# A change to a kernel

A Trainium2 kernel in raw Bass. Each change is traced through the code before it is run; then its result is given, and at the end why.

## The inputs

From the reference program:

~~~python
D_MODEL = 1024
BATCH = 1
SEQ = 512
DEPTH = 1
DEC_BATCH = 1
DEC_SEQ = 64
PAST_LEN = 512
CHUNK = 64
N_META = 16
QBLOCK = 128
EPS = 1e-6
D_SSM = 2 * D_MODEL
SSM_HEAD_DIM = 64
SSM_HEADS = D_SSM // SSM_HEAD_DIM
SSM_GROUPS = 8
SSM_HPG = SSM_HEADS // SSM_GROUPS
D_STATE = 128
CONV_W = 4
D_CONV = D_SSM + 2 * SSM_GROUPS * D_STATE
ATTN_HEADS = 16
ATTN_HEAD_DIM = 64
D_ATTN = ATTN_HEADS * ATTN_HEAD_DIM
D_FF = 2816
OFF_XBC = D_SSM
OFF_DT = OFF_XBC + D_CONV
OFF_Q = OFF_DT + SSM_HEADS
OFF_K = OFF_Q + D_ATTN
OFF_V = OFF_K + D_ATTN
OFF_F = OFF_V + D_ATTN
OFF_GS = OFF_F + ATTN_HEADS
OFF_GA = OFF_GS + D_MODEL
D_IN_PROJ = OFF_GA + D_MODEL
kernel_name = 'fox_ssd_gated_hybrid_stream'
~~~

The reference program's inputs, by name, type and shape:

~~~text
x_prompt: float32 [1, 512, 1024]
x_sample: float32 [1, 64, 1024]
cache_k: float32 [1, 1, 512, 16, 64]
cache_v: float32 [1, 1, 512, 16, 64]
cache_logf: float32 [1, 1, 512, 16]
state_ssm: float32 [1, 1, 32, 64, 128]
state_conv: float32 [1, 1, 3, 4096]
meta_tokens: float32 [16, 1024]
norm_ffn1: float32 [1, 1024]
ffn1_w_in: float32 [1, 1024, 5632]
ffn1_w_out: float32 [1, 2816, 1024]
norm_mix: float32 [1, 1024]
w_in: float32 [1, 1024, 11312]
conv_w: float32 [1, 4, 4096]
conv_b: float32 [1, 4096]
dt_bias: float32 [1, 32]
a_log: float32 [1, 32]
d_skip: float32 [1, 32]
f_bias: float32 [1, 16]
ssm_norm: float32 [1, 2048]
w_br_ssm: float32 [1, 2048, 1024]
w_br_attn: float32 [1, 1024, 1024]
w_out: float32 [1, 1024, 1024]
norm_ffn2: float32 [1, 1024]
ffn2_w_in: float32 [1, 1024, 5632]
ffn2_w_out: float32 [1, 2816, 1024]
norm_final: float32 [1024]
~~~

## The kernel

This version passes the check below. Parts that the changes do not touch are left out, as marked.

~~~python
from contextlib import ExitStack, contextmanager
import concourse.bass as bass
from concourse import mybir
F32 = mybir.dt.float32
F32R = mybir.dt.float32r
BF16 = mybir.dt.bfloat16
ALU = mybir.AluOpType
ACT = mybir.ActivationFunctionType
AX = mybir.AxisListType
P = 128
D = 1024
SAMPLE = 64
META = 16
SEQ = 512
PROMPT = META + SEQ
TOK = SAMPLE + PROMPT
PAST = 512
KT = D // P
# ... lines 19 to 21 left out
SSM_HEADS = 32
# ... lines 23 to 28 left out
OFF_Q = OFF_DT + SSM_HEADS
OFF_K = OFF_Q + D
OFF_V = OFF_K + D
OFF_F = OFF_V + D
OFF_GS = OFF_F + HEADS
OFF_GA = OFF_GS + D
# ... lines 35 to 38 left out
TILES = 5
# ... lines 40 to 42 left out
PC_CONVW, PC_CONVB, PC_NORM, PC_SSMN, PC_STATE, PC_END = 0, 128, 160, 192, 208, 304
# ... lines 44 to 51 left out
DENSE = TOK - META
DENSE_ROWS = [128, 128, 128, 128, DENSE - 512]
# ... lines 54 to 59 left out
    def up(self, k=1):
        self.n += k
        return self()
# ... lines 63 to 82 left out
PRIMED = 2
# ... lines 84 to 88 left out
OUTS = {"z": TILES, "v": TILES, "x": 2, "bc": 2, "q0": 1, "q1": 1, "k": 2, "gate": 2}
# ... lines 90 to 93 left out
JOBS = 4 * TILES
# ... lines 95 to 102 left out
QUARTERS = {1: [(0, 0), (0, 2), (0, 3), (0, 5)], 2: [(0, 2), (0, 5), (1, 0), (1, 2)], TILES: [(0, 2), (1, 2), (2, 2), (3, 2)]}
# ... lines 104 to 129 left out
def ssd_window(duos, g):
    before = {6: [("rows", 1, 0)] * (g == 0)}
    within = {
        0: some(conv_steps(g, 2, 0, (None, None, None, 1, 3, 6)) + conv_steps(g, 3, 0, (7, 10, 14, 18, 22, None))) + ((20, ("prep", g)),),
        1: some(conv_steps(g, 3, 0, (None,) * 5 + (6,))) + ((12, ("cst", g)), ),
        2: ((6, ("s1", g, 0)), (16, ("s1b", g, 0))),
        3: ((0, ("s1", g, 1)), (3, ("s2", g, 0)), (16, ("s1b", g, 1))),
        4: ((0, ("s1", g, 2)), (2, ("s2q", g, 0)), (3, ("s2", g, 1)), (16, ("s1b", g, 2)), (23, ("s2q", g, 1))),
# ... lines 138 to 144 stand in the diff
        within[6] += conv_steps(1, 0, 0, (9, 11, 13, 16, 18, 20))
        within[7] += conv_steps(1, 1, 0, (6, 10, 12, 14, 16, 20))
        within[8] += some(conv_steps(1, 2, 0, (6, 10, 16, None, None, None)))
    order = []
    for at, piece in enumerate(pieces(duos)):
# ... lines 150 to 163 left out
    at = [step[1:3] for step in order].index((0, 2))
# ... lines 165 to 167 left out
    for at, piece in enumerate(pieces(range(DUOS, DUOS + GATE_DUOS))):
# ... lines 169 to 203 left out
def lin_bank(n, t, first=False):
    if first and n == 0:
# ... lines 206 to 214 left out
    before = PAST if t == 0 else t * P - SAMPLE
    return before, before + ROWS[t]
def key_blocks(t):
    return TILES if t == 0 else t + 1
def fox_ssd_hybrid_kernel(nc, x_prompt, x_sample, cache_k, cache_v, cache_logf, state_ssm, state_conv,
                          meta_tokens, norm_ffn1, ffn1_w_in, ffn1_w_out, norm_mix, w_in, conv_w, conv_b,
                          dt_bias, a_log, d_skip, f_bias, ssm_norm, w_br_ssm, w_br_attn, w_out, norm_ffn2,
# ... lines 222 to 225 left out
    with ctx:
        def sb(name, shape, dt=F32, scope=ctx):
            return scope.enter_context(nc.sbuf_tensor(name, shape, dt))
        def sem(name):
            return ctx.enter_context(nc.semaphore(name))
# ... lines 231 to 233 left out
        acs_rows = nc.dram_tensor("acs_rows", [SSM_HEADS, TOK], F32).ap()
# ... lines 235 to 242 left out
        ones = sb("ones", [P, P])
# ... lines 244 to 248 left out
        dsk = sb("dsk", [P, SSM_HEADS])
        tokt = sb("tokt", [P, TILES, P])
        scanm = sb("scanm", [48, TOK])
        epsb = sb("epsb", [P, 1])
        rcol = sb("rcol", [P, 16])
        ps = ctx.enter_context(nc.psum_tensor("ps", [P, 8 * BANK], F32))
        passed, met = sem("passed"), sem("met")
        def bank(b, n, rows=P, at=0):
            return ps[0:rows, b * BANK + at:b * BANK + at + n]
# ... lines 258 to 265 left out
        FFN_BUFFERS = {"h": ([P, KT], F32), "xbh": ([P, KT], F32R), "xbl": ([P, KT], F32R),
                       "act": ([P], F32), "full": ([P, 2], F32), "rs": ([P], F32), "ss": ([P], F32)}
        def ffn_buffers(scope, tag, names, tok):
            return {n: sb(n + tag, FFN_BUFFERS[n][0] + [tok], FFN_BUFFERS[n][1], scope) for n in names}
        with ExitStack() as s:
            F1 = ffn_buffers(s, "1", ("h", "xbh", "xbl", "act", "rs", "full", "ss"), TOK)
            xin = sb("xin", [P, TILES, D], F32, s)
            prow = sb("prow", [P, 3, P], F32, s)
        with ExitStack() as s:
# ... lines 275 to 287 left out
            lft = sb("lft", [P, TILES, 64], F32, s)
        with ExitStack() as s:
# ... lines 290 to 293 left out
            vt = sb("vt", [P, TILES, 256], F32, s)
# ... lines 295 to 297 left out
            dec = sb("dec", [P, 4, TILES], F32, s)
# ... lines 299 to 301 left out
            zs = sb("zs", [P, 2, TILES, 256], F32, s)
# ... lines 303 to 306 left out
            with ExitStack() as g:
# ... lines 308 to 316 left out
                yg = sb("yg", [P, TILES, 256], F32, g)
# ... lines 318 to 324 left out
            with ExitStack() as g:
                bias = sb("bias", [P, 2, PAST + P + PROMPT], F32, g)
                p0 = sb("p0", [P, PAST + P], F32, g)
                pp = sb("pp", [P, 2, TOK], F32, g)
                pt = sb("pt", [P, 2, TILES * P], F32, g)
                kcr = pt[:, :, :].rearrange("p a b -> p (a b)")[:, 0:PAST * 2].rearrange("p (a c) -> p a c", a=4)
                otok = sb("otok", [P, TILES, 256], F32, g)
                ktok = sb("ktok", [P, TILES, 256], F32, g)
# ... lines 333 to 339 left out
            xul = sb("xul", [P, KT, TOK], F32R, s)
        with ExitStack() as s:
            G2 = ffn_buffers(s, "2", ("xbh", "full", "act", "rs", "ss"), DENSE)
            sb("gates_behind_heads", [P, 1178], F32, s)
            gates = sb("gates", [P, 2 * KT, DENSE], F32, s)
# ... lines 345 to 351 stand in the diff
        cleared = sem("cleared")
        lin_out, act_free, dve_free = sem("lin_out"), sem("act_free"), sem("dve_free")
        gated, full_ready, xhi_ready, x_ready = sem("gated"), sem("full_ready"), sem("xhi_ready"), sem("x_ready")
        sq_ready, sq_used, ss_ready, ss_summed = sem("sq_ready"), sem("sq_used"), sem("ss_ready"), sem("ss_summed")
        root_ready, rs_ready, a_ready, sc_ready = sem("root_ready"), sem("rs_ready"), sem("a_ready"), sem("sc_ready")
        hi_part = sem("hi_part")
        rsb_T, rsb_ready = sem("rsb_T"), sem("rsb_ready")
        h_out, h_back = sem("h_out"), [sem("h_back%d" % n) for n in range(KT // 2)]
        dch, ach, gch = sem("dch"), sem("ach"), sem("gch")
        t_pool, t_dve, t_act, t_pe, t_in, t_out = (sem("t_" + n) for n in ("pool", "dve", "act", "pe", "in", "out"))
        heads_left, ssd_left = sem("heads_left"), sem("ssd_left")
        z_used, hist_ready = sem("z_used"), sem("hist_ready")
        tap0_ready, taps_done, tanh_ready, cv_done = sem("tap0_ready"), sem("taps_done"), sem("tanh_ready"), sem("cv_done")
        brow_in, sraw_in, sraw_T, sini_ready = sem("brow_in"), sem("sraw_in"), sem("sraw_T"), sem("sini_ready")
        dec_ready, cst_T, cst_ready, cst_out = sem("dec_ready"), sem("cst_T"), sem("cst_ready"), sem("cst_out")
        xb_T, xb_ready, cb_ready, cbm_ready = sem("xb_T"), sem("xb_ready"), sem("cb_ready"), sem("cbm_ready")
        seg_ready, e_ready, m_ready, xd_ready = sem("seg_ready"), sem("e_ready"), sem("m_ready"), sem("xd_ready")
        st_ready, s_ready, yo_ready, yd_ready = sem("st_ready"), sem("s_ready"), sem("yo_ready"), sem("yd_ready")
        y_used, yg_ready, sq_done, rv_ready = sem("y_used"), sem("yg_ready"), sem("sq_done"), sem("rv_ready")
        rt_ready, yn_ready, yT_T, yT_ready, yT_out = (sem(n) for n in ("rt_ready", "yn_ready", "yT_T", "yT_ready", "yT_out"))
        st_sample = sem("st_sample")
        sf_T, sto_ready, sto_out = sem("sf_T"), sem("sto_ready"), sem("sto_out")
        kc_in, vc_in, kc_T, kc_ready = sem("kc_in"), sem("vc_in"), sem("kc_T"), sem("kc_ready")
        ktok_T, ktok_ready, k_out, v_out = sem("ktok_T"), sem("ktok_ready"), sem("k_out"), sem("v_out")
        bias_in = [sem("bias_in0"), sem("bias_in1")]
        qk_ready, s_free, p_ready, p_T = (sem(n) for n in ("qk_ready", "s_free", "p_ready", "p_T"))
        pt_ready, pv_ready, o_ready, pz_ready = sem("pt_ready"), sem("pv_ready"), sem("o_ready"), sem("pz_ready")
        o_T, oT_ready, oT_out = sem("o_T"), sem("oT_ready"), sem("oT_out")
        stage_in = [sem("stage_in0"), sem("stage_in1")]
        fin_T, fin_ready, y_out = sem("fin_T"), sem("fin_ready"), sem("y_out")
        def rows_of(w):
            return w[0].rearrange("(k p) n -> p k n", p=P)
        win1, wout1, winp = rows_of(ffn1_w_in), rows_of(ffn1_w_out), rows_of(w_in)
# ... lines 385 to 396 left out
        def _(sp):
            st = Stream()
            def load(slot, parts):
                sp.wait_ge(split_done, st.duo(PRIMED - 1))
                for dst, src in parts:
                    sp.dma_start(dst, src).then_inc(raw_ready[slot], 16)
                st.duo.up()
                st.uses[slot].up()
            def r(slot, k0, k1, c0, c1):
                return raw[:, slot, k0:k1, c0:c1]
            def wide(s, w, c):
                load(s, [(r(s, 0, 4, 0, 256), w[:, 0:4, bass.ds(c, 256)]),
                         (r(s, 4, KT, 0, 256), w[:, 4:KT, bass.ds(c, 256)])])
# ... lines 410 to 426 stand in the diff
                if n >= DUOS:
                    i, n = i + 1, n - DUOS
                kind, s, g = MID[n], MID_SLOT[n], n // 3
                if kind == "z":
                    wide(s, winp, i * 512 + g * 256)
# ... lines 432 to 447 left out
            def load_bias(i, hh):
                b, hd = hh % 2, i * 4 + hh
                for q in range(2):
                    sp.dma_start(bias[64 * q:64 * q + 64, b, 0:PAST + P],
                                 bias0_rows[bass.ds(hd, 1), q, :].to_broadcast([64, PAST + P])).then_inc(bias_in[b], 16)
                sp.dma_start(bias[:, b, PAST + P:], biasp_rows[bass.ds(hd, 1), :].to_broadcast([P, PROMPT]))\
                    .then_inc(bias_in[b], 16)
            def store_rows(to_sample, to_prompt, c, src, s):
                to_s = to_sample[0, 0].rearrange("t h d -> t (h d)")[:, bass.ds(c, 256)]
                to_p = to_prompt[0, 0].rearrange("t h d -> t (h d)")[:, bass.ds(c, 256)]
                sp.dma_start(to_s, src[0:64, 0, :]).then_inc(s, 16)
                sp.dma_start(to_p[0:64], src[64:128, 0, :]).then_inc(s, 16)
                sp.dma_start(to_p[64:448].rearrange("(t p) c -> p t c", p=P), src[:, 1:4, :]).then_inc(s, 16)
                sp.dma_start(to_p[448:528], src[0:80, 4, :]).then_inc(s, 16)
            def mid(now, steps):
                for step in flat(steps):
# ... lines 464 to 492 left out
                    elif kind == "cst":
                        sp.wait_ge(cst_ready, i * 2 + (PRIMED + g + 1))
                        for k, dst in enumerate((conv_sample[0, 0], conv_prompt[0, 0])):
                            for c0, n, off in ((0, 256, i * 512 + 256 * g), (256, P, i * 256 + (D_SSM + P * g)),
                                               (384, P, i * 256 + (D_SSM + D + P * g))):
                                sp.dma_start(dst[:, bass.ds(off, n)], cst[:, k, c0:c0 + n]).then_inc(cst_out, 16)
                    elif kind == "s4":
# ... lines 500 to 503 left out
                        for k, dst in enumerate((ssm_sample, ssm_prompt)):
                            sp.dma_start(state_rows(dst, i * 2 + g), sto[:, 2 * k:2 * k + 2, :]).then_inc(sto_out, 16)
# ... lines 506 to 534 left out
                mid(i, LOOP_STEPS)
            mid(3, LAST_STEPS)
            load_late(GATE_DUOS + 3)
            for w in (wbs[:, 0:KT], wbs[:, KT:2 * KT], wo):
                with looped(sp, 2, st.all(), [2, 1, 1, 0, 0, 0]) as i:
# ... lines 540 to 553 stand in the diff
            def link(ins):
                ins.then_inc(gch, 1)
                pool.wait_ge(gch, chain.up())
# ... lines 557 to 570 stand in the diff
            link(pool.memset(negmask[:, :, :], 0.0))
            link(pool.affine_select(out=negmask[:, :, :], in_=negmask[:, :, :], compare_op=ALU.is_ge,
                                    fill=-NEG, base=0, pattern=[[0, 2], [-1, P]], channel_multiplier=1))
            link(pool.memset(negmask[0:64, 0, 64:80], 0.0))
            link(pool.memset(mask01[:, :, :], 1.0))
# ... lines 576 to 582 left out
            pool.wait_ge(dve_free, PRIMED + 3 * KT)
            pool.dma_start(h_spill, F1["h"][:, :, :].rearrange("p k t -> p (k t)")).then_inc(h_out, 16)
            for dst, src in ((clf[:, :, :], cache_logf[0, 0].rearrange("(a p) h -> p a h", p=P)),
# ... lines 586 to 588 left out
                pool.dma_start(dst, src).then_inc(t_in, 16)
# ... lines 590 to 595 left out
            def split_quarter(slot, c, cols, other):
# ... lines 597 to 606 left out
                k = slice(2 * c, 2 * c + 2)
# ... lines 608 to 611 left out
            def mid(now, steps):
                for step in flat(steps):
# ... lines 614 to 635 left out
                    elif kind == "s1":
# ... lines 637 to 642 left out
                        for dst, src in ((xd, tokt[0:m, t, bass.ds(hs + 32, 4)]), (xdd, tokt[0:m, t, bass.ds(hs + 64, 4)]),
                                         (xsk, dsk[0:m, bass.ds(hs, 4)])):
                            last = pool.tensor_tensor(dst[0:m, b, :].rearrange("p (h c) -> p h c", h=4), xv,
                                                      src.unsqueeze(2).to_broadcast([m, 4, HD]), ALU.mult)
# ... lines 647 to 651 left out
                    elif kind == "stage":
                        pool.wait_ge(heads_left, 4 + g)
                        settle()
                        k0, k1 = ((0, 3), (3, KT))[g]
                        to = 0
                        for c0, c1 in KEPT:
# ... lines 658 to 663 stand in the diff
            link(pool.memset(qz[:, :, :], 0.0))
            for i in range(3):
                mid(i, LOOP_STEPS)
            mid(3, LAST_STEPS)
            n = X_MIX + KT
            for src, t0 in ((os_spill, 0), (os_spill, KT)):
                with looped(pool, 4, [], []) as i:
                    for b in range(2):
# ... lines 672 to 674 left out
                        for c0, c1 in KEPT:
                            pool.dma_start(G2["full"][:, b, to:to + c1 - c0],
                                           src[bass.ds(i * 2 + (t0 + b), 1), :, c0:c1].rearrange("o p t -> p (o t)"))\
# ... lines 678 to 687 left out
        def _(act):
            st = Stream()
            chain, full, roots, scaled = Count(), Count(), Count(), Count()
# ... lines 691 to 700 left out
            def split_quarter(slot, c, free_at, cols):
# ... lines 702 to 704 left out
                k = slice(2 * c, 2 * c + 2)
# ... lines 706 to 710 left out
            def square(m):
                if m >= 3:
                    act.wait_ge(sq_used, roots.n * (KT - 1) + m - 2)
                dst = G["ss"][:, :] if m == 0 else G["full"][:, m % 2, :]
                act.activation(dst, G["h"][:, m, :], ACT.Square).then_inc(sq_ready, 1)
            def root(b):
                act.wait_ge(ss_summed, roots.up())
                act.activation(in_quarters(G["rs"][:, :]), spare(b, half), ACT.Sqrt, scale=1.0 / D, bias=epsb[:, 0:1])\
                    .then_inc(root_ready, 1)
            def upper_g(dst, m, which, src):
                act.activation(dst[:, m, 0:2 * half], src, ACT.Copy, scale=par[:, PC_NORM + KT * which + m:PC_NORM + KT * which + m + 1])\
                    .then_inc(xhi_ready, 1)
            def ffn(slots, hh, b, last=False):
                def gate_duo(i, n):
                    st.out.up(2)
                    act.wait_ge(a_ready, full(PRIMED + 1))
                    act.activation(G["act"][:, :], G["act"][:, :], ACT.Silu).then_inc(gated, 1)
                    act.wait_ge(full_ready, full(PRIMED + 1))
                    act.activation(hh[:, bass.ds(i * 2 + n, 1), 0:2 * half], G["full"][:, n:n + 1, :], ACT.Copy).then_inc(xhi_ready, 1)
                    full.up()
                for t0, nt in THIRDS:
                    if t0 == 0:
                        split(1 - slots[0], st.out())
# ... lines 734 to 739 left out
                        split(slots[0], st.out(2))
# ... lines 741 to 745 left out
                    with looped(act, nt // 2 - (t0 == 0), st.all() + [full], [2, 1, 1, 4, 0, 0, 2]) as i:
                        for n, s in enumerate(slots):
                            if t0 == 0:
                                split(slots[1 - n] if n else slots[1], st.out())
# ... lines 750 to 752 left out
                            gate_duo(i + (t0 == 0), n)
                    if t0 + nt < FF // P:
                        with looped(act, 2, st.all(), [2, 1, 1, 4, 0, 0]) as i:
                            for s in slots:
# ... lines 757 to 759 left out
                    else:
                        for n, s in enumerate(slots * 2):
# ... lines 762 to 764 left out
                            for u in range(2):
                                st.out.up()
                                m = 2 * n + u
                                act.wait_ge(dve_free, PRIMED + st.dve(2 * KT + m + 1))
                                if not last:
                                    upper_g(xuh, m, NORM_MIX, G["h"][:, m, :])
                                square(m)
                        st.dve.up(3 * KT)
            G = F1
            for dst, src in (
                    (prow[:, 0, :], conv_w[0].rearrange("j (t c) -> (j t) c", c=P)),
                    (prow[0:32, 1, :], conv_b[0].rearrange("(t c) -> t c", c=P)),
                    (prow[32:40, 1, :], norm_ffn1[0].rearrange("(t c) -> t c", c=P)),
                    (prow[40:48, 1, :], norm_mix[0].rearrange("(t c) -> t c", c=P)),
# ... lines 779 to 787 stand in the diff
            act.activation(wh[:, 0], raw[:, 0], ACT.Copy).then_inc(hi_ready, 1)
            act.wait_ge(par_T, 1)
            act.activation(par[:, :], bank(3, PC_END), ACT.Copy).then_inc(par_ready, 1)
            act.wait_ge(par_ready, 1)
            act.mul(parh[:, :], par[:, 0:PC_NORM], 0.5).then_inc(par_ready, 1)
            for f in range(KT):
                act.wait_ge(lin_out, f + 1)
                upper_g(xah, f, NORM_FFN1, bank(4 + 2 * (f % 2), TOK))
                act.activation(G["h"][:, f, :], bank(4 + 2 * (f % 2), TOK), ACT.Copy).then_inc(act_free, 1)
            act.wait_ge(act_free, KT)
            ffn((0, 1), F1["xbh"], 0)
            split(1, st.out())
            st.duo.up()
            act.wait_ge(ss_summed, roots.up())
            act.activation(rcol[:, 0:4], bank(7, 4, at=504), ACT.Sqrt, scale=1.0 / D, bias=epsb[:, 0:1])
            act.activation(rcol[0:80, 4:5], bank(7, 1, 80, at=508), ACT.Sqrt, scale=1.0 / D, bias=epsb[0:80, 0:1]).then_inc(root_ready, 1)
# ... lines 804 to 808 left out
            def stage(i, n):
                k = n - 1
                if 0 <= k < JOBS:
# ... lines 812 to 816 left out
                    act.activation(pt[:, k % 2, :].rearrange("p (b q) -> p b q", b=TILES)[:, 0:nb, 0:m],
                                   bank(6, TILES * P).rearrange("p (b q) -> p b q", b=TILES)[:, 0:nb, 0:m],
                                   ACT.Copy).then_inc(pt_ready, 1)
                if n < JOBS:
# ... lines 821 to 825 left out
                    act.activation(scores(t), scores(t), ACT.Exp, scale=-1.0, bias=mx[0:m, n % 4:n % 4 + 1],
                                   accum_out=rsum[0:m, n % 4:n % 4 + 1]).then_inc(p_ready, 1)
            def mid(now, steps):
                for step in flat(steps):
# ... lines 830 to 834 left out
                    elif kind == "lin":
# ... lines 836 to 839 left out
                        if k == "z":
                            zb = (g + t) % 2
                            act.wait_ge(z_used, i * 10 + (PRIMED + 5 * g + t - 1))
                            if steps is FIRST_STEPS:
                                act.wait_ge(rs_ready, roots())
                                act.activation(zt[0:m, zb, :], bank(b, 256, m), ACT.Tanh, scale=rcol[0:m, 8 + t:9 + t])
                                act.activation(zr[0:m, zb, :], bank(b, 256, m), ACT.Copy, scale=rcol[0:m, t:t + 1]).then_inc(act_free, 1)
                            else:
                                act.activation(zt[0:m, zb, :], bank(b, 256, m), ACT.Tanh, scale=0.5)
# ... lines 849 to 859 left out
                        elif k in ("q0", "q1"):
                            p = int(k == "q1")
                            act.activation(in_halves(qz[0:HD, 2 * p, :]), halves(b)[0:HD], ACT.Copy, scale=-SCALE)
                            act.activation(in_halves(qz[HD:P, 2 * p + 1, :]), halves(b)[HD:P], ACT.Copy, scale=-SCALE).then_inc(act_free, 1)
                        elif k == "gate":
                            out = gates[:, 2 * (n - DUOS) + t, :]
                            act.activation(out[:, 0:SAMPLE], bank(b, SAMPLE), ACT.Tanh, scale=0.5)
                            act.activation(out[:, SAMPLE:HALF - META], bank(b, HALF - SAMPLE - META, at=SAMPLE + META), ACT.Tanh, scale=0.5)
                            act.activation(out[:, HALF - META:], bank(b + 1, HALF), ACT.Tanh, scale=0.5).then_inc(act_free, 1)
# ... lines 869 to 879 left out
                    elif kind == "t1a":
# ... lines 881 to 883 left out
                        act.activation(tb[:, :], tb[:, :], ACT.Ln, bias=ones[0:48, 0:1]).then_inc(t_act, 1)
# ... lines 885 to 888 left out
                    elif kind == "t4":
                        act.wait_ge(t_pe, 2)
                        tk = bank(6, TILES * P).rearrange("p (t c) -> p t c", t=TILES)
                        act.activation(tokt[:, 0:4, :], tk[:, 0:4, :], ACT.Copy)
                        act.activation(tokt[0:80, 4, :], tk[0:80, 4, :], ACT.Copy)
                        lt = bank(4, TILES * 64).rearrange("p (t c) -> p t c", t=TILES)
# ... lines 895 to 905 left out
                    elif kind == "tap0":
# ... lines 907 to 911 left out
                        act.activation(cvt[:, j % 2, :], xp[:, j, 0:CO], ACT.Identity, scale=parh[:, bass.ds(col, 1)],
                                       bias=parh[:, bass.ds(col + PC_CONVB, 1)]).then_inc(tap0_ready, 1)
# ... lines 914 to 939 left out
                    elif kind == "s3a":
                        act.wait_ge(rv_ready, i * 2 + (g + 1))
                        act.activation(ssq[:, 0:4], ssq[:, 0:4], ACT.Sqrt)
                        act.activation(ssq[0:80, 4:5], ssq[0:80, 4:5], ACT.Sqrt).then_inc(rt_ready, 1)
                    elif kind == "s3":
                        for j, b in enumerate((6, 4)):
# ... lines 946 to 948 left out
                            act.activation(yT[:, j, :], bank(b, TOK), ACT.Copy,
                                           scale=par[:, bass.ds(i * 4 + (PC_SSMN + 2 * g + j), 1)]).then_inc(yT_ready, 1)
                    elif kind == "s4":
# ... lines 952 to 955 left out
                    elif kind == "enter":
                        act.wait_ge(ssd_left, i + 1)
                        for n in range(3):
                            act.wait_ge(ktok_T, i * 3 + (n + 1))
                            m, t1 = ROWS[2 * n], min(2 * n + 2, TILES)
# ... lines 961 to 979 left out
            G, half = G2, DENSE // 2
            stage = [Count(1), Count(1)]
            def x_upper(dst, k, b):
# ... lines 983 to 985 left out
                act.activation(dst[:, bass.ds(k, 1), 0:2 * half], G["full"][:, b:b + 1, :], ACT.Copy).then_inc(xhi_ready, 1)
            for part, dst in enumerate((xah, G["xbh"], xah)):
                act.wait_ge(lin_out, st.out())
                loads = part < 2
                with looped(act, 2, st.all() + stage, [2, 1, 1, 4, 0, 4] + [2 * loads, 2 * loads]) as i:
                    for n, s in enumerate((1, 0)):
                        split(1 - s, st.out())
                        st.duo.up()
                        for u in range(2):
# ... lines 995 to 997 left out
                            if loads:
                                x_upper(dst, m, u)
                            else:
                                act.wait_ge(dve_free, PRIMED + st.dve())
                                act.activation(dst[:, bass.ds(m, 1), 0:2 * half], G["h"][:, bass.ds(m, 1), :], ACT.Copy).then_inc(xhi_ready, 1)
            for n, s in enumerate((1, 0, 1, 0)):
                split(1 - s, st.out())
                st.duo.up()
                for u in range(2):
                    st.out.up()
                    st.dve.up()
                    m = 2 * n + u
                    act.wait_ge(dve_free, PRIMED + st.dve())
                    upper_g(G["xbh"], m, NORM_FFN2, G["h"][:, m, :])
                    square(m)
            ffn((1, 0), xah, 4, last=True)
            act.wait_ge(ss_summed, roots.up())
            act.activation(rcol[:, 0:4], bank(7, 4, at=504), ACT.Sqrt, scale=1.0 / D, bias=epsb[:, 0:1])
            act.activation(rcol[0:64, 4:5], bank(7, 1, 64, at=508), ACT.Sqrt, scale=1.0 / D, bias=epsb[0:64, 0:1]).then_inc(root_ready, 1)
            for f in range(KT):
                act.wait_ge(dve_free, PRIMED + 7 * KT + 2 * KT + f + 1)
                if f >= 2:
                    act.wait_ge(fin_T, PRIMED + f - 1)
                act.activation(G["full"][:, f % 2, :], G["h"][:, f, :], ACT.Copy,
                               scale=par[:, PC_NORM + KT * NORM_FINAL + f:PC_NORM + KT * NORM_FINAL + f + 1]).then_inc(sc_ready, 1)
        @block.vector
        def _(dve):
            st = Stream()
            chain, full, xhi, nsplit = Count(), Count(), Count(), Count()
            half = HALF
            for s in (split_done, dve_free, a_ready, full_ready, taps_done, cv_done, seg_ready, cbm_ready, m_ready, s_ready, y_used, yg_ready, s_free):
# ... lines 1029 to 1036 left out
            def x_lower(dst, k, src, hi):
                dve.wait_ge(xhi_ready, xhi.up())
                dve.tensor_tensor(dst[:, bass.ds(k, 1), 0:2 * half], src, hi[:, bass.ds(k, 1), 0:2 * half].bitcast(F32), ALU.subtract)\
                    .then_inc(x_ready, 1)
            def lower_g(dst, hi, m, which):
                dve.wait_ge(xhi_ready, xhi.up())
                dve.scalar_tensor_tensor(out=dst[:, m, 0:2 * half], in0=G["h"][:, m, :],
                                         scalar=par[:, PC_NORM + KT * which + m:PC_NORM + KT * which + m + 1],
                                         in1=hi[:, m, 0:2 * half].bitcast(F32), op0=ALU.mult, op1=ALU.subtract).then_inc(x_ready, 1)
            def gather(m):
# ... lines 1047 to 1049 left out
                if m > 1:
                    dve.wait_ge(sq_used, roots.n * (KT - 1) + m - 1)
                ins = dve.tensor_tensor(G["ss"][:, :], G["ss"][:, :], G["full"][:, m % 2, :], ALU.add)
                ins.then_inc(sq_used, 1)
                if m == KT - 1:
                    dve.wait_ge(sq_used, roots.n * (KT - 1) + m)
                    dve.sem_inc(ss_ready, 1)
            def inverse():
                dve.wait_ge(root_ready, roots.up())
                dve.reciprocal(G["rs"][:, :], G["rs"][:, :]).then_inc(rs_ready, 1)
                dve.wait_ge(rs_ready, roots())
            def add_to_h(m, b, again):
                dve.wait_ge(lin_out, st.out.up())
                if again:
                    dve.wait_ge(dve_free, st.dve(PRIMED + 1 - KT))
                hm = in_halves(G["h"][:, bass.ds(m, 1), :].rearrange("p o t -> p (o t)"))
                dve.scalar_tensor_tensor(out=hm, in0=halves(b, half=half), scalar=0.5, in1=hm, op0=ALU.mult, op1=ALU.add)\
                    .then_inc(dve_free, 1)
                st.dve.up()
            def ffn(slots, hh, hl, last=False):
                def gate_duo(i, n):
                    rs = in_halves(G["rs"][:, :])
                    dve.wait_ge(lin_out, st.out.up())
                    dve.tensor_tensor(in_halves(G["act"][:, :]), halves(4 * n, half=half), rs, ALU.mult).then_inc(a_ready, 1)
                    dve.wait_ge(lin_out, st.out.up())
                    link(dve.tensor_tensor(in_halves(G["full"][:, n, :]), halves(4 * n + 2, half=half), rs, ALU.mult))
                    dve.wait_ge(gated, hid.up())
                    dve.tensor_tensor(G["full"][:, n, :], G["full"][:, n, :], G["act"][:, :], ALU.mult).then_inc(full_ready, 1)
                    full.up()
                    dve.wait_ge(full_ready, full(PRIMED))
                    x_lower(hl, i * 2 + n, G["full"][:, n:n + 1, :], hh)
# ... lines 1081 to 1084 left out
                for t0, nt in THIRDS:
                    if t0 == 0:
                        next_split(1 - slots[0])
# ... lines 1088 to 1090 left out
                        next_split(slots[0])
# ... lines 1092 to 1094 left out
                    with looped(dve, nt // 2 - (t0 == 0), st.all() + [full, xhi, nsplit, hid, chain], [2, 1, 1, 4, 0, 0, 2, 2, 2, 2, 2]) as i:
                        for n, s in enumerate(slots):
                            next_split((slots[1 - n] if n else slots[1]) if t0 == 0 else 1 - s)
                            gate_duo(i + (t0 == 0), n)
                    if t0 + nt < FF // P:
                        with looped(dve, 2, st.all() + [nsplit], [2, 1, 1, 4, 0, 4, 2]) as i:
                            for n, s in enumerate(slots):
                                next_split(1 - s)
                                for u in range(2):
                                    add_to_h(i * 4 + (2 * n + u), 2 * (2 * n + u), t0 > 0)
                        continue
                    for n, s in enumerate(slots * 2):
# ... lines 1107 to 1115 left out
                    if not last:
                        dve.wait_ge(dve_free, st.dve(PRIMED))
                        lower_g(xul, xuh, KT - 1, NORM_MIX)
                    gather(KT - 1)
            roots, hid, squares, hparts = Count(), Count(), Count(), Count()
            dve.wait_ge(consts, 2)
            G = F1
# ... lines 1123 to 1127 left out
            ffn((0, 1), F1["xbh"], F1["xbl"])
# ... lines 1129 to 1131 left out
            dve.wait_ge(root_ready, roots.up())
            dve.reciprocal(rcol[:, 0:4], rcol[:, 0:4])
            link(dve.reciprocal(rcol[0:80, 4:5], rcol[0:80, 4:5]))
            dve.tensor_scalar(rcol[:, 8:12], rcol[:, 0:4], 0.5, None, ALU.mult)
            dve.tensor_scalar(rcol[0:80, 12:13], rcol[0:80, 4:5], 0.5, None, ALU.mult).then_inc(rs_ready, 1)
# ... lines 1137 to 1160 left out
            def mid(now, steps):
                for step in flat(steps):
# ... lines 1163 to 1257 left out
                    elif kind == "s1b":
# ... lines 1259 to 1265 left out
                        dve.tensor_tensor(mb[0:m, tau % 2, :, 0:m], eb[0:m, :, 0:m],
                                          cbm[0:m, 0:m].unsqueeze(1).to_broadcast([m, 4, m]), ALU.mult).then_inc(m_ready, 1)
# ... lines 1268 to 1326 left out
            G = G2
            dve.wait_ge(split_done, PRIMED + SPLITS_MIX + 4 * DUOS + GATE_DUOS)
            dve.wait_ge(act_free, KT + 1 + 4 * MID_OUTS + GATE_OUTS)
            for part, (hi, lo) in enumerate(((xah, xal), (G["xbh"], G["xbl"]), (xah, xal))):
                with looped(dve, 2, [nsplit, xhi, st.out, st.dve, chain], [2, 4, 4, 4, 4 * (part in (1, 2))]) as i:
                    for n, s in enumerate((1, 0)):
                        split(1 - s)
                        for u in range(2):
# ... lines 1335 to 1340 left out
                            to = hm if part == 0 else in_halves(G["act"][:, :])
                            if part:
                                dve.wait_ge(dve_free, st.dve(PRIMED))
# ... lines 1344 to 1347 left out
                            ins.then_inc(dve_free, 1)
                            st.dve.up()
                            if part == 2:
                                dve.wait_ge(dve_free, st.dve(PRIMED))
                                x_lower(lo, m, G["h"][:, bass.ds(m, 1), :], hi)
            for n, s in enumerate((1, 0, 1, 0)):
                split(1 - s)
                for u in range(2):
# ... lines 1356 to 1359 left out
                    if m:
                        lower_g(G["xbl"], G["xbh"], m - 1, NORM_FFN2)
                        gather(m - 1)
            dve.wait_ge(dve_free, st.dve(PRIMED))
            lower_g(G["xbl"], G["xbh"], KT - 1, NORM_FFN2)
            gather(KT - 1)
            ffn((1, 0), xah, xal, last=True)
            dve.wait_ge(root_ready, roots.up())
            dve.reciprocal(rcol[:, 0:4], rcol[:, 0:4])
            dve.reciprocal(rcol[0:64, 4:5], rcol[0:64, 4:5]).then_inc(rs_ready, 1)
            dve.wait_ge(rs_ready, roots())
            for f in range(KT):
                dve.wait_ge(fin_T, PRIMED + f + 1)
                pv = bank(2 * (f % 4), TILES * P).rearrange("p (t c) -> p t c", t=TILES)
                dve.tensor_tensor(ytok[:, 0:4, f * P:(f + 1) * P], pv[:, 0:4, :],
                                  rcol[:, 0:4].unsqueeze(2).to_broadcast([P, 4, P]), ALU.mult)
                dve.tensor_scalar(ytok[0:64, 4, f * P:(f + 1) * P], pv[0:64, 4, :], rcol[0:64, 4:5], None, ALU.mult).then_inc(fin_ready, 1)
        @block.tensor
        def _(pe):
            st = Stream()
            xr, full, hid, roots = Count(), Count(), Count(), Count()
# ... lines 1381 to 1410 left out
            def sum_squares(b):
                pe.wait_ge(ss_ready, roots.up())
                for a in range(4):
                    ins = pe.matmul(bank(b + a, half // 2, at=half), ones[:, :], G["ss"][:, a * half // 2:(a + 1) * half // 2],
                                    start=True, stop=True)
                ins.then_inc(ss_summed, 1)
            def ffn(slots, xh, xl, hh, hl, sums, opening=lambda at: None):
                def gate_duo(s, n, tiles_after=None, a_between=lambda at: None, b_between=lambda at: None):
                    duo_split()
                    pe.wait_ge(dve_free, st.dve(PRIMED - 2 * (n == 0)))
                    pe.wait_ge(a_ready, hid(PRIMED - 1))
                    hid.up()
                    unit(s, 0, xh, xl, KT, 4 * n, tiles_after=tiles_after, between=a_between)
                    pe.wait_ge(full_ready, full(PRIMED - 1))
                    unit(s, 1, xh, xl, KT, 4 * n + 2, between=b_between)
                    full.up()
                for t0, nt in THIRDS:
                    if t0 == 0:
                        n_at, u_at, at, b = sums
                        hooks = {(n, u): lambda now: None for n in range(2) for u in range(2)}
                        hooks[0, 0] = opening
                        hooks[n_at, u_at] = lambda now: sum_squares(b) if now == at else None
                        for n, s in enumerate(slots):
                            gate_duo(s, n, xr() - KT if n == 0 else None, hooks[n, 0], hooks[n, 1])
                            if n == n_at:
                                pe.wait_ge(root_ready, roots())
                    with looped(pe, nt // 2 - (t0 == 0), st.all() + [full, hid], [2, 0, 0, 4, 0, 0, 2, 2]) as i:
                        for n, s in enumerate(slots):
                            gate_duo(s, n)
                    xr.up(nt)
                    with looped(pe, 2, st.all(), [2, 0, 0, 4, 0, 4]) as i:
                        for n, s in enumerate(slots):
                            duo_split()
                            for u in range(2):
                                pe.wait_ge(x_ready, xr() - 1)
                                pe.wait_ge(dve_free, st.dve(PRIMED - 1))
                                unit(s, u, hh, hl, nt, 2 * (2 * n + u),
                                     before_last=lambda: pe.wait_ge(x_ready, xr()))
                                st.dve.up()
            def turn(out, in_):
                k = in_.shape[0]
# ... lines 1452 to 1463 stand in the diff
                    ins = turn(bank(4 + 2 * (f % 2), ROWS[t], at=t * P), xin[0:ROWS[t], t, f * P:(f + 1) * P])
                ins.then_inc(lin_out, 1)
            def opening(at):
                if at % 3 == 2 and at // 3 + 2 < KT:
# ... lines 1468 to 1474 left out
            ffn((0, 1), xah, xal, F1["xbh"], F1["xbl"], (1, 0, 11, 0), opening)
            xr.up(KT)
            duo_split()
            pe.wait_ge(dve_free, st.dve(PRIMED - 3))
            def token_sums(at):
                if at == 17:
                    pe.wait_ge(ss_ready, roots.up())
                    for t in range(TILES):
                        m = ROWS[t]
                        ins = pe.matmul(bank(7, 1, m, at=504 + t), F1["ss"][:, t * P:t * P + m], ones[:, 0:1], start=True, stop=True)
                    ins.then_inc(ss_summed, 1)
# ... lines 1486 to 1488 left out
            def give(i, k):
# ... lines 1490 to 1494 left out
                for b in range(nb):
                    c = slice(HD * hh, HD * hh + HD)
# ... lines 1497 to 1517 left out
            def turn_probs(i, k):
# ... lines 1519 to 1526 left out
                for b in range(key_blocks(t)):
                    kw = P if b < 4 or t == 0 else ROWS[4]
                    src = p0[:, b * P:b * P + P] if t == 0 else pp[0:m, t % 2, b * P:b * P + kw]
                    ins = turn(bank(6, m, kw, at=b * P), src)
# ... lines 1531 to 1541 left out
            def mid(i, steps):
                for step in steps:
# ... lines 1544 to 1568 left out
                    elif kind == "rsrow":
                        pe.wait_ge(rs_ready, roots())
                        for t in range(TILES):
                            m = ROWS[t]
                            ins = pe.matmul(bank(4, m, at=t * P), rcol[0:m, t:t + 1].to_broadcast([m, P]), ident[0:m, 0:m],
# ... lines 1574 to 1581 left out
                    elif kind == "t4":
                        pe.wait_ge(t_dve, 3)
                        pe.wait_ge(t_act, 3)
                        for t in range(TILES):
# ... lines 1586 to 1603 left out
                    elif kind == "s1":
                        t = step[2]
                        m, tau, c = ROWS[t], 5 * g + t, slice(t * P, t * P + ROWS[t])
# ... lines 1607 to 1615 left out
                    elif kind == "s2":
                        t = step[2]
                        m, tau, c = ROWS[t], 5 * g + t, slice(t * P, t * P + ROWS[t])
# ... lines 1619 to 1641 left out
                    elif kind == "s3":
# ... lines 1643 to 1645 left out
                        for j, b in enumerate((6, 4)):
                            for t in range(TILES):
                                ins = turn(bank(b, ROWS[t], at=t * P), yg[0:ROWS[t], t, j * P:(j + 1) * P])
                            ins.then_inc(yT_T, 1)
                    elif kind == "s4":
# ... lines 1651 to 1655 left out
                    elif kind == "enter":
# ... lines 1657 to 1659 left out
                        for n in range(3):
                            for t in range(2 * n, min(2 * n + 2, TILES)):
# ... lines 1662 to 1671 left out
                    elif kind == "leave":
                        pe.wait_ge(o_ready, i * JOBS + JOBS)
                        for p in range(2):
                            for t in range(TILES):
# ... lines 1676 to 1681 left out
            G, half = G2, DENSE // 2
# ... lines 1683 to 1685 left out
            for xh, xl in ((G["xbh"], G["xbl"]), (xah, xal), (G["xbh"], G["xbl"]), (xah, xal)):
                xr.up(KT)
                for n, s in enumerate((1, 0, 1, 0)):
                    duo_split()
                    for u in range(2):
                        pe.wait_ge(dve_free, st.dve(PRIMED - 1))
                        unit(s, u, xh, xl, KT, 2 * (2 * (n % 2) + u), tiles_after=xr() - KT if n == u == 0 else None)
# ... lines 1693 to 1705 stand in the diff
                    pe.wait_ge(fin_ready, f - 3)
                for t in range(TILES):
                    m = DENSE_ROWS[t]
                    ins = turn(bank(2 * (f % 4), P, m, at=t * P), G["full"][:, f % 2, t * P:t * P + m])
                ins.then_inc(fin_T, 1)
_INS = ["x_prompt", "x_sample", "cache_k", "cache_v", "cache_logf", "state_ssm", "state_conv", "meta_tokens",
        "norm_ffn1", "ffn1_w_in", "ffn1_w_out", "norm_mix", "w_in", "conv_w", "conv_b", "dt_bias", "a_log", "d_skip",
        "f_bias", "ssm_norm", "w_br_ssm", "w_br_attn", "w_out", "norm_ffn2", "ffn2_w_in", "ffn2_w_out", "norm_final"]
_OUTS = [(1, SEQ, D), (1, SAMPLE, D), (1, 1, PROMPT, HEADS, HD), (1, 1, PROMPT, HEADS, HD), (1, 1, PROMPT, HEADS),
         (1, 1, SSM_HEADS, HD, NSTATE), (1, 1, 3, D_CONV), (1, 1, SAMPLE, HEADS, HD), (1, 1, SAMPLE, HEADS, HD),
         (1, 1, SAMPLE, HEADS), (1, 1, SSM_HEADS, HD, NSTATE), (1, 1, 3, D_CONV)]
# ... lines 1717 to 1732 left out
~~~

## The check

Each version is built for the chip and then run in the instruction-level simulator with its race detector on. The run must end, and the outputs must be finite and agree with the reference within bounds. A version can fail by a data race, a semaphore race, a deadlock, NaN or inf, wrong values, a read of memory that it has not written, or a refusal by the build. The simulator fills memory that was never written with NaN and refuses most reads of bytes that still belong to an earlier tile.

## Change 1, to the kernel above

~~~diff
--- before.py
+++ after.py
@@ -138,7 +138,7 @@
         5: ((0, ("s1", g, 3)), (1, ("s2", g, 2)), (7, ("s1b", g, 3)), (9, ("s1", g, 4)), (9, ("s2q", g, 2)), (10, ("s2", g, 3)),
             (16, ("s1b", g, 4)), (19, ("s2q", g, 3)), (20, ("s2", g, 4))),
         6: ((7, ("s2q", g, 4)), (18, ("s3a", g))),
-        7: ((2, ("s3b", g)), (11, ("s3", g)), (20, ("s4", g))),
+        7: ((2, ("s3b", g)), (15, ("s3", g)), (22, ("s4", g))),
         8: ((14, ("fetch",)),) * (g == 1),
     }
     if g == 0:
@@ -345,7 +345,8 @@
             G2.update(ffn_buffers(s, "2", ("h", "xbl"), DENSE))
             ytok = gates[:, 0:9, :].rearrange("p a b -> p (a b)")[:, 0:TILES * D].rearrange(
                 "p (t c) -> p t c", t=TILES)
-        x_in = sem("x_in")
+        x_in = [sem("x_in0"), sem("x_in1")]
+        dsk_in = sem("dsk_in")
         par_in, consts, par_T, par_ready = sem("par_in"), sem("consts"), sem("par_T"), sem("par_ready")
         raw_ready = [sem("raw_ready0"), sem("raw_ready1")]
         hi_ready, split_done, key_split = sem("hi_ready"), sem("split_done"), sem("key_split")
@@ -410,17 +411,19 @@
             def pair(s, w, c, apart):
                 load(s, [(r(s, 0, KT, 0, P), w[:, :, bass.ds(c, P)]),
                          (r(s, 0, KT, P, 256), w[:, :, bass.ds(c + apart, P)])])
-            def ffn(win, wout, slots):
+            def ffn(win, wout, slots, first=False):
                 for t0, nt in THIRDS:
                     with looped(sp, nt // 2, st.all(), [2, 1, 1, 0, 0, 0]) as i:
                         for n, s in enumerate(slots):
+                            if first and t0 == 0 and n == 1:
+                                sp.wait_ge(x_in[1], 16 * 5)
                             pair(s, win, i * 256 + (t0 + n) * P, FF)
                     with looped(sp, 2, st.all(), [2, 1, 1, 0, 0, 0]) as i:
                         for n, s in enumerate(slots):
                             c, m = i * 512 + n * 256, nt // 2
                             load(s, [(r(s, 0, m, 0, 256), wout[:, t0:t0 + m, bass.ds(c, 256)]),
                                      (r(s, m, nt, 0, 256), wout[:, t0 + m:t0 + nt, bass.ds(c, 256)])])
-            ffn(win1, wout1, (0, 1))
+            ffn(win1, wout1, (0, 1), first=True)
             load(0, [(r(0, 0, KT, 0, SSM_HEADS), winp[:, :, OFF_DT:OFF_DT + SSM_HEADS]),
                      (r(0, 0, KT, SSM_HEADS, 48), winp[:, :, OFF_F:OFF_F + HEADS])])
             def load_mid(i, n):
@@ -540,14 +543,14 @@
                     for n, s in enumerate((1, 0)):
                         wide(s, w, i * 512 + n * 256)
             ffn(win2, wout2, (1, 0))
-            for f in (KT // 2, KT):
-                c = slice((f - KT // 2) * P, f * P)
+            for f in range(2, KT + 1, 2):
+                c = slice((f - 2) * P, f * P)
                 sp.wait_ge(fin_ready, f)
                 sp.dma_start(y_prompt[0, 64:448, c].rearrange("(t p) c -> p t c", p=P), ytok[:, 1:4, c]).then_inc(y_out, 16)
                 sp.dma_start(y_sample[0, :, c], ytok[0:64, 0, c]).then_inc(y_out, 16)
                 sp.dma_start(y_prompt[0, 0:64, c], ytok[64:128, 0, c]).then_inc(y_out, 16)
                 sp.dma_start(y_prompt[0, 448:512, c], ytok[0:64, 4, c]).then_inc(y_out, 16)
-            sp.wait_ge(y_out, 128)
+            sp.wait_ge(y_out, 256)
         @block.gpsimd
         def _(pool):
             chain = Count()
@@ -557,14 +560,18 @@
             def settle():
                 pool.sem_inc(passed, 1)
             pool.sem_inc(z_used, PRIMED)
-            for dst, src in ((xin[0:64, 0, :], x_sample[0]), (xin[64:80, 0, :], meta_tokens),
-                             (xin[80:128, 0, :], x_prompt[0, 0:48]),
-                             (xin[:, 1:4, :], x_prompt[0, 48:432].rearrange("(t p) c -> p t c", p=P)),
-                             (xin[0:80, 4, :], x_prompt[0, 432:512])):
-                pool.dma_start(dst, src).then_inc(x_in, 16)
+            def input_half(n):
+                c = slice(n * D // 2, (n + 1) * D // 2)
+                for dst, src in ((xin[0:64, 0, c], x_sample[0, :, c]), (xin[64:80, 0, c], meta_tokens[:, c]),
+                                 (xin[80:128, 0, c], x_prompt[0, 0:48, c]),
+                                 (xin[:, 1:4, c], x_prompt[0, 48:432, c].rearrange("(t p) c -> p t c", p=P)),
+                                 (xin[0:80, 4, c], x_prompt[0, 432:512, c])):
+                    pool.dma_start(dst, src).then_inc(x_in[n], 16)
+            input_half(0)
             link(pool.memset(ident[:, :], 0.0))
             link(pool.affine_select(out=ident[:, :], in_=ident[:, :], compare_op=ALU.not_equal, fill=1.0,
                                     base=0, pattern=[[-1, P]], channel_multiplier=1))
+            input_half(1)
             pool.tensor_copy(identb[:, :], ident[:, :])
             pool.memset(epsb[:, :], EPS)
             pool.memset(ones[:, :], 1.0).then_inc(consts, 1)
@@ -658,6 +665,7 @@
                             pool.dma_start(G2["h"][:, k0:k1, to:to + c1 - c0], oa_spill[k0:k1, :, c0:c1].rearrange("j p t -> p j t"))\
                                 .then_inc(stage_in[g], 16)
                             to += c1 - c0
+            pool.wait_ge(dsk_in, 16)
             mid(0, FIRST_STEPS)
             pool.wait_ge(h_out, 16)
             pool.wait_ge(x_ready, X_MIX)
@@ -779,9 +787,9 @@
                     (prow[48:56, 1, :], norm_ffn2[0].rearrange("(t c) -> t c", c=P)),
                     (prow[56:64, 1, :], norm_final.rearrange("(t c) -> t c", c=P)),
                     (prow[64:80, 1, :], ssm_norm[0].rearrange("(t c) -> t c", c=P)),
-                    (prow[0:96, 2, :], state_conv[0, 0].rearrange("r (t c) -> (r t) c", c=P)),
-                    (dsk[:, :], d_skip[0:1, :].to_broadcast([P, SSM_HEADS]))):
+                    (prow[0:96, 2, :], state_conv[0, 0].rearrange("r (t c) -> (r t) c", c=P))):
                 act.dma_start(dst, src).then_inc(par_in, 16)
+            act.dma_start(dsk[:, :], d_skip[0:1, :].to_broadcast([P, SSM_HEADS])).then_inc(dsk_in, 16)
             act.wait_ge(consts, 1)
             act.wait_ge(raw_ready[0], 32)
             st.uses[0].up()
@@ -1452,12 +1460,13 @@
                 return pe.transpose(out, in_, ident[0:k, 0:k])
             G = F1
             pe.wait_ge(consts, 2)
-            pe.wait_ge(par_in, 16 * 9)
+            pe.wait_ge(par_in, 16 * 8)
             turn(bank(3, P), prow[:, 0, :])
             turn(bank(3, 80, at=P), prow[0:80, 1, :])
             turn(bank(3, 96, at=208), prow[0:96, 2, :]).then_inc(par_T, 1)
-            pe.wait_ge(x_in, 16 * 5)
             def feature_tile(f):
+                if f % 4 == 0:
+                    pe.wait_ge(x_in[f // 4], 16 * 5)
                 if f >= 2:
                     pe.wait_ge(act_free, f - 1)
                 for t in range(TILES):
@@ -1693,13 +1702,15 @@
                         st.dve.up()
             xr.up(KT)
             ffn((1, 0), G["xbh"], G["xbl"], xah, xal, (0, 1, 2, 4))
-            pe.wait_ge(ss_ready, roots.up())
-            for t in range(TILES):
-                m = DENSE_ROWS[t]
-                ins = pe.matmul(bank(7, 1, m, at=504 + t), G["ss"][:, t * P:t * P + m], ones[:, 0:1], start=True, stop=True)
-            ins.then_inc(ss_summed, 1)
+            pe.wait_ge(dve_free, PRIMED + 9 * KT + 6)
             for f in range(KT):
                 pe.wait_ge(sc_ready, KT + f + 1)
+                if f == 2:
+                    pe.wait_ge(ss_ready, roots.up())
+                    for t in range(TILES):
+                        m = DENSE_ROWS[t]
+                        ins = pe.matmul(bank(7, 1, m, at=504 + t), G["ss"][:, t * P:t * P + m], ones[:, 0:1], start=True, stop=True)
+                    ins.then_inc(ss_summed, 1)
                 if f == 3:
                     pe.wait_ge(root_ready, roots())
                 if f >= 4:
~~~

### Trace

1. The diff, hunk by hunk.
- `ssd_window`: `s3` moves from 11 to 15 and `s4` from 20 to 22 in piece 7; banks 6 and 4, `yT`, `sto`.
- Semaphores: `x_in` becomes a pair and `dsk_in` is new.
- SP `ffn`: gains `first`, with a wait on `x_in[1]` at 80.
- SP tail: four output groups of two feature tiles, `y_out` target 256.
- Pool head: `xin` is loaded in two column halves around the `ident` build.
- Pool: `wait_ge(dsk_in, 16)` before `mid(0, FIRST_STEPS)`.
- ACT head: `dsk` gets its own semaphore.
- PE head: `par_in` target 16*8; `x_in[f // 4]` waited inside `feature_tile`.
- PE tail: the `ss_ready` wait and the bank 7 sums move into the loop at `f == 2`; a `dve_free` wait stands in front of the loop.

2. Schedule move. The steps go from 11 to 15 and from 20 to 22, and `s3b` at 2 still precedes `s3`, which precedes `s4`. `s3` writes banks 6 and 4, then ACT evacuates with `yT_ready`. Do the later positions overtake a neighbour using the same banks? The orders are built from this common table, but the `pieces` expansion and the waits around `s3` are in left-out lines. Nothing printed shows a break.

3. Input halves. `input_half(0)` covers columns 0:512 and `input_half(1)` covers 512:1024, with five DMAs of 16 each, so 80 per semaphore. `feature_tile(0)` waits `x_in[0]` at 80 and reads `xin[..., 0:128]`; `f = 3` ends at column 512; `f = 4` waits `x_in[1]` and begins at column 512; `f = 7` ends at 1024. Each wait asks for the full total of its own semaphore, so no partial completion can satisfy it. `opening` calls the tiles at `at // 3 + 2`, in increasing order, so tiles 5 to 7 follow tile 4's wait on the same PE queue.

4. Could SP's added wait close a cycle? It waits for `x_in[1]` before the second pair of the first third. Pool issues that half after `link(memset)` and `link(affine_select)`, which wait only for Pool's own `gch`. Nothing Pool waits for there depends on a weight load. In later trips of the loop the value 80 is already reached. Closed.

5. `par_in` and `dsk`. The ACT list now holds `conv_w`, `conv_b`, `norm_ffn1`, `norm_mix`, `norm_ffn2`, `norm_final`, `ssm_norm` and `state_conv`: eight DMAs, 128, equal to 16*8. `dsk` is read in the printed code only by Pool's `xsk` product in `s1`. Pool waits `dsk_in` at 16 before its first `mid`, so the read is ordered behind the load.

6. Output stores. `for f in range(2, KT + 1, 2)` gives f = 2, 4, 6, 8 with columns 0:256, 256:512, 512:768, 768:1024. DVE increments `fin_ready` once per feature tile, after writing both parts of `ytok`. The stores for f = 2 read columns that DVE does not write again. Four trips of four DMAs give 16*16 = 256. Closed by the arithmetic.

7. PE tail, PSUM side. The last eight down-projection outputs use banks 0, 2, 4, 6 twice, so m = 4..7 sit in pairs 0/1, 2/3, 4/5, 6/7. ACT's `PRIMED + 7 * KT + 2 * KT + f + 1` fixes `dve_free` after output m as PRIMED + 9*KT + m + 1. The new wait at +6 therefore means m = 5 has been read: pairs 0/1 and 2/3 are free for f = 0 and 1. Does f = 2 overwrite pair 4/5 too early? At f = 2 the `ss_ready` wait follows DVE's `gather(KT - 1)`, which follows every `add_to_h`, so pairs 4/5 and 6/7 are free. At f = 3, writing bank 7, the `root_ready` wait covers ACT's reads at 504. No collision.

8. PE tail, order of waits. Who lets PE pass `pe.wait_ge(sc_ready, KT + f + 1)` at f = 0, value 9? The printed producer is ACT's last loop: `act.activation(G["full"][:, f % 2, :], ...).then_inc(sc_ready, 1)`. In front of that loop ACT executes `act.wait_ge(ss_summed, roots.up())`, then the two Sqrt activations from bank 7 into `rcol`. No diff hunk touches this ACT block.

9. Who raises `ss_summed` for that wait? Printed increments are PE's: `sum_squares` in the first FFN, `token_sums`, `sum_squares` in the second FFN, and the final sums. ACT needs the fourth. That one now sits inside `if f == 2:`, reached only after PE passes the `sc_ready` waits for f = 0, 1 and 2, values 9, 10 and 11.

10. Can `sc_ready` reach 9 by another route? The first eight increments come from left-out lines. In the passing kernel, 9 is also the value that must order ACT's f = 0 write of `G["full"]` before PE's transpose of it; an extra earlier increment would leave that read unordered. So increment 9 is ACT's f = 0 copy. Likewise the fourth `ss_summed` orders the bank 7 sums before the Sqrt reads, so it cannot arrive early. The Trainium architecture page states that each engine has its own instruction stream and synchronises only by semaphores; ACT's copy cannot run ahead of the wait in its own stream.

11. The cycle by value: PE stops at f = 0 for `sc_ready` 9; ACT stops for `ss_summed` 4; DVE stops for `root_ready`, which ACT raises after its Sqrt; SP stops at `fin_ready` 2. The new `dve_free` wait is satisfied and does not help. Before the change, PE made the sums before its first `sc_ready` wait, so the cycle was open.

12. Weighing. The input split, the `dsk` semaphore, the store counts and the PSUM reuse hold. The PE tail waits on ACT while ACT waits on sums that PE would make two iterations later, on every schedule. No earlier certain fault is visible in the printed lines. The forecast is a hang near the end of the run, with ACT and PE blocked on each other.

Verdict before the run: it deadlocks (chance of passing: 4 in 100).

### Result

The version deadlocked.

~~~text
DeadlockException: Deadlock detected!
simulate(): machine quiescent with 31 timeline(s) still parked — deadlock:
  core 0 I-1055: parked on SemWait { wait: SyncWait { sync_type: semaphore, id: 212, ant_name: Some("fin_ready"), wait_mode: sem_ge_imm, wait_value: Some(2), wait_reg: None }, receive_overhead_ns: 0 }
  core 0 I-20785: parked on SemWait { wait: SyncWait { sync_type: semaphore, id: 129, ant_name: Some("sc_ready"), wait_mode: sem_ge_imm, wait_value: Some(9), wait_reg: None }, receive_overhead_ns: 29 }
  core 0 I-20857: parked on SemWait { wait: SyncWait { sync_type: semaphore, id: 96, ant_name: Some("barrier_Pool_Activation_PE_DVE_SP_gather"), wait_mode: sem_ge_imm, wait_value: Some(4), wait_reg: None }, receive_overhead_ns: 8 }
  core 0 I-5006: parked on SemWait { wait: SyncWait { sync_type: semaphore, id: 125, ant_name: Some("ss_summed"), wait_mode: sem_ge_imm, wait_value: Some(4), wait_reg: None }, receive_overhead_ns: 8 }
[cut]
~~~

## Trying a fix

Steps 8 to 11 found this cycle: I-20785 is PE at sc_ready 9, I-5006 is ACT at ss_summed 4, and I-1055 is SP at fin_ready 2. The remaining timelines are cut. ACT must copy tiles 0 to 2 before its wait, with G["full"] guarded.

~~~diff
--- before.py
+++ after.py
@@ -1020,8 +1020,11 @@
                     square(m)
             ffn((1, 0), xah, 4, last=True)
-            act.wait_ge(ss_summed, roots.up())
-            act.activation(rcol[:, 0:4], bank(7, 4, at=504), ACT.Sqrt, scale=1.0 / D, bias=epsb[:, 0:1])
-            act.activation(rcol[0:64, 4:5], bank(7, 1, 64, at=508), ACT.Sqrt, scale=1.0 / D, bias=epsb[0:64, 0:1]).then_inc(root_ready, 1)
             for f in range(KT):
+                if f < 2:
+                    act.wait_ge(sq_used, roots.n * (KT - 1) + KT - 2 + f)
+                if f == 3:
+                    act.wait_ge(ss_summed, roots.up())
+                    act.activation(rcol[:, 0:4], bank(7, 4, at=504), ACT.Sqrt, scale=1.0 / D, bias=epsb[:, 0:1])
+                    act.activation(rcol[0:64, 4:5], bank(7, 1, 64, at=508), ACT.Sqrt, scale=1.0 / D, bias=epsb[0:64, 0:1]).then_inc(root_ready, 1)
                 act.wait_ge(dve_free, PRIMED + 7 * KT + 2 * KT + f + 1)
                 if f >= 2:
~~~

ACT now raises sc_ready to 11 before it waits for ss_summed 4, so PE reaches its sums; the roots precede PE's f = 3 wait. The old wait also kept ACT's copies behind DVE's last gathers of G["full"]. The sq_used waits, 27 and 28 if roots.n is 3, replace that order for halves 0 and 1. The remaining risk is a race in left-out lines or one that the hang hid. Chance of passing: 88 in 100.

The patched version passed the check.

The run confirms that the patch cures the cycle with the input halves, store groups and loop-borne sums all kept (not run on a chip). ACT's copies from f = 3 on still come after its wait for the sums. "must copy tiles 0 to 2" holds only while PE keeps its order: issuing the sums ahead of the `sc_ready` wait at f = 2 would need two copies. "The remaining timelines are cut": I-20857, parked on a barrier, is printed. The `sq_used` guards were not tested alone.

## Why change 1 failed

The rule comes from the architecture page: each engine runs its own stream and synchronises only through semaphores. The passing kernel made the sums before PE's first final `sc_ready` wait, so the same ACT block was harmless there, and its early `ss_summed` wait also kept ACT's copies behind `gather`. The hang page names unsatisfiable waits as a cause of hangs, so a chip would hang too (not run).

The trace in hindsight. The forecast before the run was right. Steps 8 to 11 decided it, and they hold.

Step 10 inferred the first eight `sc_ready` increments from left-out lines. The message prints the value waited for, not the count reached: it shows that no other route supplied the ninth increment, but not where the first eight come from. Step 11's DVE wait for `root_ready` follows from the code, but is not in the uncut part of the message.

Step 2 rested on left-out lines; the patched version keeps that schedule move and passed the check, which bears the step out. The failing version stopped before any final transpose was issued, so the tail bank reuse of step 7 and the stores of step 6 first ran in the patched version, which passed with both.

To carry over. When a producer is moved into a loop on one engine, check every wait now standing before it against the other engine's program order: here the consumer's wait stood before the loop that feeds the producer's first trip.
